# A change to a kernel

A Trainium2 kernel in raw Bass. Each change is traced through the code before it is run; then its result is given, and at the end why.

## The inputs

From the reference program:

~~~python
D_MODEL = 1024
BATCH = 1
SEQ = 256
DEPTH = 1
D_MIX = D_MODEL
D_POOL = D_MIX // 2
D_ATTN = D_MIX - D_POOL
POOL_WINDOWS = (2, 4, 8, 16)
N_POOL_GROUPS = len(POOL_WINDOWS)
POOL_GROUP_DIM = D_POOL // N_POOL_GROUPS
HEAD_DIM = 64
N_HEADS = D_ATTN // HEAD_DIM
DILATION_PAIRS = ((128, 1), (512, 4), (2048, 16))
Q_BLOCK = 128
D_PROJ_IN = D_POOL + 3 * D_ATTN
D_FF = 2816
N_MOD = 9
EPS = 1e-6
DEPTH_2 = 2
N_MIXERS = 2
N_HEADS_2 = D_MODEL // HEAD_DIM
MIX_WIDTH = N_HEADS_2 * HEAD_DIM
N_KV_A = max(1, N_HEADS_2 // 8)
N_KV_B = max(1, N_HEADS_2 // 4)
WINDOW = 128
MOBA_BLOCK = 256
MOBA_TOPK = 3
MOBA_Q_CHUNK = 16
ROPE_THETA = 10000.0
NORM_EPS = 1e-5
NEG = -1e30
N_LAYERS_A = (DEPTH_2 + 1) // 2
N_LAYERS_B = DEPTH_2 // 2
IN_A = 2 * MIX_WIDTH + 2 * N_KV_A * HEAD_DIM
IN_B = 2 * MIX_WIDTH + 2 * N_KV_B * HEAD_DIM
_drawn_inputs = setup_inputs
def setup_inputs(seed=0):
    out = dict(first_inputs(seed))
    for name, value in second_inputs(seed + 1).items():
        if name != "x":
            out[name + "_2"] = value
    return out
def setup_inputs(seed=0):
    import zlib
    import numpy as np
    out = dict(_drawn_inputs(seed))
    spreads = {}
    factors = {'b_ada': 2.69,
     'g_ffn1': 7.367,
     'g_mix': 4.872,
     'pool_scale': 5.284,
     'g_ffn2': 7.279,
     'norm_g_2': 8.0,
     'sinks_a_2': 5.317,
     'final_g_2': 2.943}
    for name, (base, spread) in spreads.items():
        noise = np.random.default_rng([zlib.crc32(name.encode()), seed]).standard_normal(out[name].shape)
        drawn = base * np.exp(spread * noise) if base else spread * noise
        out[name] = jnp.asarray(drawn.astype(out[name].dtype))
    for name, factor in factors.items():
        out[name] = (out[name] * factor).astype(out[name].dtype)
    return out
~~~

## The kernel

This version passes the check below. Parts that the changes do not touch are left out, as marked.

~~~python
from contextlib import ExitStack
import numpy as np
import concourse.bass as bass
from concourse import mybir
F32 = mybir.dt.float32
F32R = mybir.dt.float32r
ALU = mybir.AluOpType
ACT = mybir.ActivationFunctionType
AX_X = mybir.AxisListType.X
P = 128
S = 256
D = 1024
DC = D // P
F = 2816
UC = 256
UNIT = DC * UC
FB = F // UC
NS = 3
# ... lines 19 to 22 left out
MOD_UNITS = 9 * D // UC
MOD_START = 2 * D // UC
SW = 384
C_IDENT, C_ROT, C_DIST, C_MULT, C_WIN, C_CAUSAL = 0, 128, 256, 640, 1024, 1408
C_COS, C_SIN, C_COUNT, C_END = 1792, 2048, 2304, 2368
# ... lines 28 to 50 left out
    return out
MIX_NORM = {"pool": 1, "window": 4, "causal": 5}
# ... lines 53 to 67 stand in the diff
            for i in range(1, 4):
                order += [f"Q{i}", f"TPV{i - 1}", "ROTQ", f"Z{i}", f"SC{i}"]
# ... lines 70 to 109 left out
        for st, after in zip(steps, steps[1:]):
            st["next"] = after
        if name == "pool":
            u += 3 * FB
        plans[name] = steps
# ... lines 115 to 137 stand in the diff
RESIDUAL = {1: 0, 2: 1, 3: 2, 5: 3}
def build(nc, x, c, w_ada, b_ada, g_ffn1, w1_gate, w1_up, w1_down, g_mix, w_in, w_pool, pool_scale, w_out,
          g_ffn2, w2_gate, w2_up, w2_down, g_final, norm_g_2, w_in_a_2, sinks_a_2, w_in_b_2, w_out_2,
          final_g_2, shape_consts, out):
    with ExitStack() as ctx:
        def sb(name, shape, dt=F32):
            return ctx.enter_context(nc.sbuf_tensor(name, shape, dt))
        def sem(name):
            return ctx.enter_context(nc.semaphore(name))
        raw = sb("raw", [P, NS, UNIT])
        whi = sb("whi", [P, NS, UNIT], F32R)
        wlo = sb("wlo", [P, NS, UNIT], F32R)
        ada = sb("ada", [P, 2, DC, UC])
        macc = sb("macc", [P, 2, UC])
        hT = sb("hT", [P, DC, S])
# ... lines 153 to 156 left out
        sq = sb("sq", [P, 4, S])
        tn = sb("tn", [P, 4, S])
        std = sb("std", [P, S])
        rstd = sb("rstd", [P, S])
        xo = sb("xo", [P, 2, D])
        hhi = sb("hhi", [P, 2, S], F32R)
        hlo = sb("hlo", [P, 2, S], F32R)
        kraw = sb("kraw", [P, 2, S])
        kd = sb("kd", [P, 4, S])
        qraw = sb("qraw", [P, 2, S])
# ... lines 167 to 175 stand in the diff
        ones = sb("ones", [P, P])
        wpool = sb("wpool", [P, 4, P])
        biasT = sb("biasT", [P, 72])
        gainT = sb("gainT", [P, 60])
        cpad = sb("cpad", [P, DC, 32])
# ... lines 181 to 192 left out
        den = sb("den", [P, 4, 2])
        esink = sb("esink", [P, 4, 2])
# ... lines 195 to 200 stand in the diff
        stat = ctx.enter_context(nc.psum_tensor("stat", [P, 512], F32))
        tp = [tp0, acc[2]]
        rot_ps = sc[0]
        out_acc = {1: [acc[0], acc[1]] * 2, 3: [acc[1], acc[0]] * 2, "last": [acc[1], acc[0], acc[2], acc[3]]}
# ... lines 205 to 213 stand in the diff
        rcol_ps = stat[:, S + 8:S + 10]
        plain_sq = [tmp[:, m, 0:S] for m in range(4)] + [pw[:, m, 0:S] for m in range(2)] + [og[:, m] for m in range(2)]
        sz_flat, q_flat = sz[:, :, :].rearrange("p b n -> p (b n)"), qraw[:, :, :].rearrange("p b n -> p (b n)")
        tn_flat = tn[:, :, :].rearrange("p b n -> p (b n)")
        alibi_at = [alibi[:, 0], alibi[:, 1], fgain[:, 0:SW], fgain[:, SW:2 * SW], sz_flat[:, 0:SW], q_flat[:, 0:SW],
# ... lines 219 to 225 stand in the diff
        rotation = consts[:, C_ROT:C_ROT + P]
        cos2 = cos_r.unsqueeze(1).to_broadcast([P, 2, S])
# ... lines 228 to 230 left out
        hidden = tmp[:, 2:4, 0:S]
        hid_hi = [hhi, yhi[:, 0:2]]
# ... lines 233 to 242 stand in the diff
        ffn_used = sem("ffn_used")
        consts_in = sem("consts_in")
        wpool_in = sem("wpool_in")
        tables_in = sem("tables_in")
# ... lines 247 to 250 left out
        row_done = sem("row_done")
        ada_in = [sem(f"ada_in{s}") for s in range(3)]
        set_done = sem("set_done")
        rows_t = sem("rows_t")
# ... lines 255 to 263 stand in the diff
        sq_done = sem("sq_done")
        sqs_done = sem("sqs_done")
        ss_done = sem("ss_done")
        std_done = sem("std_done")
        cols_done = sem("cols_done")
# ... lines 269 to 279 left out
        nlo_done = sem("nlo_done")
# ... lines 281 to 295 left out
        sm_read = sem("sm_read")
# ... lines 297 to 316 left out
        block = ctx.enter_context(nc.Block())
# ... lines 318 to 323 left out
        w_ada_v = by_chunk(w_ada[0])
# ... lines 325 to 342 left out
        def _(sp):
            def load_unit(u, view, add=0, reps=None):
                if u >= NS or reps is not None:
# ... lines 346 to 367 stand in the diff
            sp.dma_start(rowsB[0:8, :], g_ffn1.rearrange("a (k p) -> (a k) p", p=P)).then_inc(rows_in, 16)
            sp.dma_start(rowsA, b_ada.rearrange("a (k p) -> (a k) p", p=P)).then_inc(rows_in, 16)
            for n in range(8):
# ... lines 371 to 374 left out
                k, col = n % 4, START_QUADS[n // 4] * UC
# ... lines 376 to 378 left out
            for f in range(2):
                base = FFN_UNIT[f]
                gate, up, down = ffn_w[f]
# ... lines 382 to 388 stand in the diff
                    sp.dma_start(sinks[:, :], sinks_a_2.to_broadcast([P, 16])).then_inc(late_in, 16)
                first = f == 0
                if first:
                    sp.wait_ge(row_done, 6)
                    load_unit(2, gate[:, :, UC:2 * UC])
                    load_unit(3, up[:, :, UC:2 * UC])
                    sp.wait_ge(row_done, MOD_START)
# ... lines 396 to 425 stand in the diff
                            continue
                        n = st["i"] if st["kind"] != "OUTB" else 0
                        if st["kind"] in ("OUTB", "OUT"):
                            load_unit(st["u"], out_w[name][:, :, n * UC:(n + 1) * UC])
                        else:
                            at = first_col[name][st["kind"]] + n * UC
# ... lines 432 to 440 left out
        def _(pool):
            steps = [0]
            def link(ins):
# ... lines 444 to 453 stand in the diff
                    if m > 1:
                        pool.wait_ge(sqs_done, 3 * (k - 1) + m - 1)
                    first = sq[:, 0] if m == 1 else std[:, :]
                    nc.gpsimd.tensor_tensor(std[:, :], first, sq[:, m], ALU.add).then_inc(sqs_done, 1)
# ... lines 458 to 468 stand in the diff
                nc.gpsimd.tensor_tensor(alibi_at[h], alibi_at[h], consts[:, C_MULT:C_MULT + SW],
                                        ALU.add).then_inc(alibi_done, 1)
            def pooling(g):
                src = tmp[:, g]
# ... lines 473 to 496 left out
            pool.wait_ge(nlo_done, DC * (tnum[1] + 1))
            bias(6)
# ... lines 499 to 506 stand in the diff
                ins = nc.gpsimd.tensor_tensor(plain_sq[0], plain_sq[0], plain_sq[m], ALU.add)
# ... lines 508 to 512 left out
        def _(act):
            def high(u, reps=None, by=None):
# ... lines 515 to 517 left out
                act.wait_ge(landed[u % NS], n + 16 * reps if reps is not None else n)
                nc.scalar.activation(whi[:, u % NS], raw[:, u % NS], ACT.Copy).then_inc(hi_done, 1)
# ... lines 520 to 531 stand in the diff
                nc.scalar.activation(junk[:, n:n + 1], tiny[:, 0:1], ACT.Sqrt)
            def deviation(k):
                act.wait_ge(ss_done, DC + 5 * k)
# ... lines 535 to 775 left out
            load_exp()
# ... lines 777 to 785 stand in the diff
            ffn(1)
            high(FFN_UNIT[1] + 3 * FB + 2)
# ... lines 788 to 801 left out
        def _(dve):
            steps = [0]
            def link(ins):
                steps[0] += 1
                ins.then_inc(dve_step, 1)
                dve.wait_ge(dve_step, steps[0])
            def low(u, reps=None):
                if u >= UNITS:
                    return
# ... lines 811 to 816 stand in the diff
                    bank = acc[m // 2] if k in (1, 3) else out_acc[RESIDUAL[k]][m // 2]
# ... lines 818 to 820 left out
                    else:
                        gate = mod[:, 40 + m:41 + m] if k == 2 else gate_h[:, k // 2, m:m + 1]
                        ins = nc.vector.scalar_tensor_tensor(out=hT[:, m], in0=upd, scalar=gate, in1=hT[:, m],
                                                             op0=ALU.mult, op1=ALU.add)
                    ins.then_inc(res_done, 1)
            def inverse_deviation(k):
# ... lines 827 to 841 stand in the diff
                            dve.wait_ge(nlo_done, DC * tnum[k] + m - 3)
                        nc.vector.scalar_tensor_tensor(out=tn[:, m % 4], in0=hT[:, m], scalar=norm_gain(k, m),
                                                       in1=rstd[:, :], op0=ALU.mult, op1=ALU.mult).then_inc(t_done, 1)
# ... lines 845 to 864 left out
            def plain_inverse():
                dve.wait_ge(plain_std, 1)
                link(nc.vector.reciprocal(rstd3, std[:, :]))
            def first_output(chunks):
# ... lines 869 to 890 stand in the diff
                nc.vector.tensor_tensor(mod[:, cols], ps[:, 0:2 * count], biasT[:, cols],
                                        ALU.add).then_inc(mod_done, count)
            def coefficient(k, lo=0, up=8):
                return nc.vector.scalar_tensor_tensor(
                    out=coefA[:, k, lo:up], in0=mod[:, 24 * k + 8 + lo:24 * k + 8 + up], scalar=1.0,
                    in1=gainT[:, gain_col[k] + lo:gain_col[k] + up], op0=ALU.add, op1=ALU.mult)
            def start_copy(q):
                dve.wait_ge(row_done, 4 * q + 4)
                nc.vector.tensor_copy(macc[:, q], row_ps[q][:, 0:UC]).then_inc(macc_done, 1)
            def start_out(q):
                dve.wait_ge(mod_cols, q + 1)
                cols = slice(2 * START_QUADS[q], 2 * START_QUADS[q] + 8)
# ... lines 903 to 919 stand in the diff
            def job(st):
                if st["kind"] == "W":
                    dve.wait_ge(yhi_done, st["y"] + 1)
# ... lines 923 to 929 stand in the diff
            def rope(st):
                one = st["mixer"] == "window" and st["kind"] == "ROTK"
# ... lines 932 to 998 left out
                    ins = nc.vector.tensor_tensor(xo[:, b, cols], out_acc["last"][j][:, b * S:(b + 1) * S], fgain[:, cols],
                                                  ALU.mult)
                ins.then_inc(gained, 1)
            def mixer(name):
                before, query = None, None
                for st in PLANS[name]:
# ... lines 1005 to 1056 left out
                    elif kind in ("OUTB", "OUT"):
                        if name != "causal":
                            residual(MIX_NORM[name] + 1, range(2 * st["i"], 2 * st["i"] + 2))
# ... lines 1060 to 1077 stand in the diff
                pair = acc[st["p"] % 2][:, :].rearrange("p (b n) -> p b n", b=2)
                nc.vector.tensor_tensor(pair, pair, rstd2, ALU.mult).then_inc(zr_done, 1)
            def gate(st):
# ... lines 1081 to 1084 left out
            def ffn(f):
                base, n0 = FFN_UNIT[f], FB * f
                done = (FB * 3 - 1) * f
                up_ps = sc[1][:, :].rearrange("p (b n) -> p b n", b=2)
                def hidden_product(i, reps=None):
                    add = reps if reps is not None else 0
                    dve.wait_ge(silu_done, n0 + i + 1 + add)
                    if n0 + i > 0:
                        dve.wait_ge(hlo_done, n0 + i + add)
                    nc.vector.tensor_tensor(hidden, silu_g, up_ps, ALU.mult).then_inc(hid_done, 1)
                def hidden_low(i, reps=None, buf=0):
                    dve.wait_ge(hhi_done, n0 + i + 1 + (reps if reps is not None else 0))
                    nc.vector.tensor_tensor(hid_lo[buf][:, :, :], hidden, hid_hi[buf][:, :, :].bitcast(F32),
                                            ALU.subtract).then_inc(hlo_done, 1)
                low(base + 3)
                dve.wait_ge(ffn_used, done + 2)
                hidden_product(0)
# ... lines 1102 to 1126 stand in the diff
                dve.wait_ge(ffn_used, 3 * n + done + 4)
                hidden_product(n + 1)
                hidden_low(n + 1, buf=1)
                low(u + 4)
# ... lines 1131 to 1137 stand in the diff
                    mod_out(8, mod1_ps, 4)
                    dve.wait_ge(mod_done, 12)
# ... lines 1140 to 1142 left out
                else:
                    for m in range(DC):
                        residual(3, (m,))
                        if m:
# ... lines 1147 to 1154 stand in the diff
            nc.vector.memset(tiny[:, 0:1], EPS1)
            nc.vector.memset(tiny[:, 1:2], EPS2)
# ... lines 1157 to 1180 left out
            for m in range(DC):
                dve.wait_ge(nhi_done, m + 1)
                nc.vector.scalar_tensor_tensor(out=nlo[:, m], in0=vp[:, m], scalar=norm_shift(0, m),
                                               in1=nhi[:, m].bitcast(F32), op0=ALU.add,
                                               op1=ALU.subtract).then_inc(nlo_done, 1)
            low(1)
# ... lines 1187 to 1192 stand in the diff
            normalise(2)
            low(FFN_UNIT[1] + 2)
# ... lines 1195 to 1213 left out
        def _(pe):
            mm = nc.tensor.matmul
# ... lines 1216 to 1219 left out
            def sum_squares(k, m, first, last=False):
                if m is None:
# ... lines 1222 to 1228 stand in the diff
                    sum_squares(k, None, True)
                elif n == 7:
                    sum_squares(k, 4, False)
                    sum_squares(k, 5, False)
            def sums_after(k):
# ... lines 1234 to 1244 stand in the diff
                q, k = n // 4, n % 4
                for i in range(2):
                    for g in range(4):
                        ins = mm(row_ps[q][32 * g:32 * g + 32, 0:UC], cpad[:, 2 * k + i, :],
# ... lines 1249 to 1275 stand in the diff
                ins.then_inc(mod_cols, 1)
            def start_sums(q):
                pe.wait_ge(macc_done, q + 1)
                select_sums(q, start_ps[q])
            def project(bank, slot, k=None, chunks=(0, 1), over=range(DC)):
                hi, lo = rows8(whi, slot), rows8(wlo, slot)
                order = [(m, ch) for m in chunks for ch in range(DC)]
                if k is not None:
                    order = [(m, ch) for ch in over for m in chunks]
# ... lines 1285 to 1303 left out
            def job(st):
# ... lines 1305 to 1339 left out
                    ins = project(bank, u % NS, chunks=(1,))
# ... lines 1341 to 1348 stand in the diff
                elif kind == "Z":
# ... lines 1350 to 1485 left out
            def out_step(st, before, part):
# ... lines 1487 to 1530 left out
                else:
                    if j >= 2:
                        pe.wait_ge(res_done, DC * k + 2 * (j - 1))
                    for m in range(2):
# ... lines 1535 to 1540 stand in the diff
                    kind = st["kind"]
                    if st.get("job"):
                        job(st)
                    elif kind == "OUTC":
                        part = st
# ... lines 1546 to 1559 left out
                    elif kind == "TPV":
                        attend(st, before["kind"] == "Q")
# ... lines 1562 to 1577 stand in the diff
                def gate(u, i, reps=None, norm=None):
                    add = reps if reps is not None else 0
                    pe.wait_ge(lo_done, u + 1 + 3 * add)
# ... lines 1581 to 1583 left out
                def up(u, i, reps=None):
                    add = reps if reps is not None else 0
# ... lines 1586 to 1606 left out
                for m, ins in down(base + 4, 0):
                    if m == DC - 1:
                        ins.then_inc(ffn_used, 1)
                with pe.Fori(1, FB - 1) as j:
                    gate(base + 2, 1, reps=j)
                    up(base + 3, 1, reps=j)
# ... lines 1613 to 1639 stand in the diff
            nc.tensor.transpose(sc[0][:, 128:188], rowsB, ident[0:60, 0:60]).then_inc(rows_t, 1)
            pe.wait_ge(x_in, 16)
            for m in range(DC):
                for b in range(2):
                    at = (m % 2) * S + b * P
# ... lines 1645 to 1669 left out
    done = 0
    for name in ("pool", "window", "causal"):
        for st in PLANS[name]:
# ... lines 1673 to 1695 left out
~~~

## The check

Each version is built for the chip and then run in the instruction-level simulator with its race detector on. The run must end, and the outputs must be finite and agree with the reference within bounds. A version can fail by a data race, a semaphore race, a deadlock, NaN or inf, wrong values, a read of memory that it has not written, or a refusal by the build. The simulator fills memory that was never written with NaN and refuses most reads of bytes that still belong to an earlier tile.

## Change 1, to the kernel above

~~~diff
--- before.py
+++ after.py
@@ -53,15 +53,14 @@
 STAT = {4: 3, 5: 4}
 def mixer_plan():
     u, p, r, h, g, y, z = 3 * FB, 0, 0, 0, 0, 0, 0
-    mods = 20
+    mods = 28
     plans = {}
     for name in ("pool", "window", "causal"):
         steps = []
         first_job, first_head, first_pair, first_y, first_rot = p, h, g, y, r
         if name == "pool":
-            order = ["U0", "ROW22", "U1", "ROW23", "K0", "MOD20", "ROW24", "K1", "ROW25", "V0", "ROW26", "Q0",
-                     "ROW27", "W0", "W1", "MOD24", "V1", "SC0", "Q1", "TPV0", "SC1", "OUTA", "OUTC", "TPV1", "OUTB",
-                     "ROW28", "OUT1", "ROW29", "OUT2", "ROW30", "OUT3", "MOD28"]
+            order = ["U0", "ROW31", "U1", "K0", "MOD28", "K1", "V0", "Q0", "W0", "W1", "V1", "SC0", "Q1", "TPV0",
+                     "SC1", "OUTA", "OUTC", "TPV1", "OUTB", "OUT1", "OUT2", "OUT3"]
         else:
             order = ["KV0", "ROTK", "Q0"] if name == "window" else ["K0", "Q0", "ROTK", "V0"]
             order += ["ROTQ", "Z0", "SC0"]
@@ -115,23 +114,17 @@
     assert u == 3 * FB + 12 + 3 * FB + 13 + 14
     return plans, u
 PLANS, UNITS = mixer_plan()
-BY_ROWS = range(19, 32)
-ADA_SLOT = {a: 1 if 9 <= a < 19 else a % 2 for a in range(MOD_START, MOD_UNITS)}
-ADA_SLOT.update({a: (0, 2, 1)[(a - 19) % 3] for a in BY_ROWS})
-def macc_slot(a):
-    return a - 10 if 10 <= a < 19 else a - 34 if a >= 34 else None
+BY_ROWS = range(28, 36)
+CHAINED = range(8, 28)
+ADA_SLOT = {a: (a - 8) % 3 for a in range(MOD_START, MOD_UNITS)}
 def ada_landings(a):
-    return 16 * sum(ADA_SLOT[n] == ADA_SLOT[a] for n in range(MOD_START, a + 1))
-def products(a):
-    return sum(n not in BY_ROWS for n in range(MOD_START, a + 1))
-FIRST_QUAD = 20
-def quad(a):
-    return (a - FIRST_QUAD) // 4
+    return 16 * ((a - 8) // 3 + 1)
+def rows_upto(a):
+    return MOD_START + a - 28
+def chained_upto(a):
+    return 2 * (a - 8)
 def sums_upto(a):
-    return a - 6 if a <= FIRST_QUAD else a - 15
-SUMS_AHEAD = 14
-def slot_before(a):
-    return max([n for n in range(MOD_START, a) if ADA_SLOT[n] == ADA_SLOT[a]], default=-1)
+    return a - 6 if a <= 28 else 23 if a <= 32 else 24
 START_QUADS = (4, 0)
 FFN_UNIT = (0, 3 * FB + 12)
 FFN_NORM = (0, 2)
@@ -167,9 +160,8 @@
         qT = sb("qT", [P, 2, S])
         vp = sb("vp", [P, 10, UC])
         sz = sb("sz", [P, 2, S])
-        probT = sb("probT", [P, 2, SW])
+        out_prob = sb("out_prob", [P, 2 * S + 2 * SW])
         alibi = sb("alibi", [P, 2, SW])
-        og = sb("og", [P, 2, S])
         yhi = sb("yhi", [P, DC, S], F32R)
         ylo = sb("ylo", [P, DC, S], F32R)
         consts = sb("consts", [P, C_END])
@@ -195,6 +187,8 @@
         rden = sb("rden", [P, 4, 2])
         fss = sb("fss", [P, 2, 4])
         fst = sb("fst", [P, 3, 2])
+        og = out_prob[:, 0:2 * S].rearrange("p (b n) -> p b n", b=2)
+        probT = out_prob[:, 2 * S:].rearrange("p (b n) -> p b n", b=2)
         acc = [ctx.enter_context(nc.psum_tensor(f"acc{i}", [P, 512], F32)) for i in range(4)]
         sc = [ctx.enter_context(nc.psum_tensor(f"sc{i}", [P, 512], F32)) for i in range(2)]
         tp0 = ctx.enter_context(nc.psum_tensor("tp0", [P, 512], F32))
@@ -205,9 +199,9 @@
         o_ps = [acc[3], stat]
         ss_ps = stat[:, 0:S]
         mod1_ps, mod2_ps, mod3_ps = stat[:, S:S + 8], sc[0][:, 0:16], acc[3][:, 0:8]
+        mod4_ps = sc[0][:, 16:32]
         row_ps = acc[0:2]
-        late_row_ps = [acc[2], tp0]
-        quad_ps = [acc[2], tp0, acc[2]]
+        quad_ps = tp0
         start_ps = [tp0, acc[2]]
         rope_c, rope_s = tn[:, 0:2], tn[:, 2:4]
         cos_r, sin_r, rstd3 = sq[:, 0], sq[:, 1], sq[:, 2]
@@ -219,7 +213,9 @@
                     tn_flat[:, 0:SW], tn_flat[:, SW:2 * SW]]
         vv = vp[:, 0:4, :].rearrange("p (b k) n -> p b (k n)", b=2)
         prob = vp[:, 4:10, :].rearrange("p k n -> p (k n)").rearrange("p (s n) -> p s n", s=4)
-        sums_at = vp[:, :, :].rearrange("p k n -> p (k n)")
+        chain_at = [vp[:, 0:4].rearrange("p k n -> p (k n)"), vp[:, 4:8].rearrange("p k n -> p (k n)"),
+                    tn[:, :, :].rearrange("p k n -> p (k n)"), kd[:, :, :].rearrange("p k n -> p (k n)"),
+                    out_prob[:, 0:4 * UC]]
         rowsA = kd[0:72, 0, 0:P]
         rowsB = kd[0:60, 1, 0:P]
         ident = consts[:, C_IDENT:C_IDENT + P]
@@ -233,10 +229,9 @@
         hid_lo = [hlo, ylo[:, 0:2]]
         start_slots = [raw[:, n, :].rearrange("p (c n) -> p c n", c=2) for n in (1, 2)] + [
             ada[:, n].rearrange("p c n -> p (c n)").rearrange("p (c n) -> p c n", c=2) for n in range(2)]
-        ada_at = [ada[:, 0], ada[:, 1], xo[:, :, :].rearrange("p b n -> p (b n)").rearrange("p (c n) -> p c n", c=DC)]
         quad_at = [t.rearrange("p c n -> p (c n)").rearrange("p (c n) -> p c n", c=2) for t in (ada[:, 0], ada[:, 1])]
         quad_at.append(xo[:, :, :])
-        c_mul = cpad[:, :, 0:1].to_broadcast([P, DC, UC])
+        late_sq = [kraw[:, 0], kraw[:, 1], qT[:, 0], qT[:, 1]]
         landed = [sem(f"landed{s}") for s in range(NS)]
         hi_done = sem("hi_done")
         lo_done = sem("lo_done")
@@ -255,9 +250,8 @@
         gains_done = sem("gains_done")
         c_done = sem("c_done")
         x_t = sem("x_t")
-        prod_done = sem("prod_done")
+        chained = sem("chained")
         macc_done = sem("macc_done")
-        halved = sem("halved")
         mod_cols = sem("mod_cols")
         mod_done = sem("mod_done")
         res_done = sem("res_done")
@@ -346,22 +340,17 @@
                     sp.wait_ge(lo_done, u - NS + 1 + (3 * reps if reps is not None else 0))
                 sp.dma_start(raw[:, u % NS, :].rearrange("p (c n) -> p c n", c=view.shape[1]),
                              view).then_inc(landed[u % NS], 16)
-            def load_ada(a, reps=None):
-                col = a * UC if reps is None else reps * UC + a * UC
-                last = slot_before(a)
+            def load_ada(a):
+                q, k, last = (a - 8) // 4, a % 4, a - 3
                 if last in BY_ROWS:
-                    sp.wait_ge(row_done, MOD_START + last - 19 + 1)
-                elif last >= 0:
-                    sp.wait_ge(macc_done, sums_upto(last + 1) + (reps if reps is not None else 0))
+                    sp.wait_ge(row_done, rows_upto(last + 1))
+                elif last in CHAINED:
+                    sp.wait_ge(chained, chained_upto(last + 1))
                 elif ADA_SLOT[a] == 2:
                     sp.wait_ge(x_t, DC)
-                if FIRST_QUAD <= a < 32:
-                    q, k = quad(a), a % 4
-                    col = (FIRST_QUAD + 4 * q) * UC
-                    sp.dma_start(quad_at[ADA_SLOT[a]], w_ada_v[:, 2 * k:2 * k + 2, col:col + 4 * UC]
-                                 ).then_inc(ada_in[ADA_SLOT[a]], 16)
-                    return
-                sp.dma_start(ada_at[ADA_SLOT[a]], w_ada_v[:, :, bass.ds(col, UC)]).then_inc(ada_in[ADA_SLOT[a]], 16)
+                col = (8 + 4 * q) * UC
+                sp.dma_start(quad_at[ADA_SLOT[a]], w_ada_v[:, 2 * k:2 * k + 2, col:col + 4 * UC]
+                             ).then_inc(ada_in[ADA_SLOT[a]], 16)
             sp.dma_start(xo[:, :, :], x[0].rearrange("(b p) n -> p b n", p=P)).then_inc(x_in, 16)
             sp.dma_start(consts[:, 0:P], shape_consts[:, 0:P]).then_inc(consts_in, 16)
             sp.dma_start(rowsB[52:60, :], c.rearrange("a (k p) -> (a k) p", p=P)).then_inc(rows_in, 16)
@@ -382,7 +371,6 @@
                 if f == 1:
                     load_unit(base, gate[:, :, 0:UC])
                     load_unit(base + 1, up[:, :, 0:UC])
-                    load_ada(31)
                     sp.wait_ge(sm_read, 4)
                     sp.dma_start(fgain[:, :], final_g_2.rearrange("(a n) -> a n", a=1).to_broadcast([P, D])
                                  ).then_inc(late_in, 16)
@@ -396,30 +384,30 @@
                     load_ada(8)
                     load_ada(9)
                     load_unit(4, down[:, 0:2, :])
-                for start, end in ((1, 4), (4, FB - 1)) if first else ((0, 1), (1, 4), (4, FB - 1)):
-                    with sp.Fori(start, end) as j:
+                    for j in range(1, FB - 1):
                         u = base + 2
-                        load_unit(u, gate[:, :, bass.ds(j * UC + UC, UC)], reps=j)
-                        load_unit(u + 1, up[:, :, bass.ds(j * UC + UC, UC)], reps=j)
-                        load_unit(u + 2, down[:, bass.ds(j * 2, 2), :], reps=j)
-                        if first:
-                            load_ada(10, reps=j - 1)
-                    if end == 4 and first:
-                        sp.dma_start(consts[:, P:C_END], shape_consts[:, P:C_END]).then_inc(tables_in, 16)
-                        load_ada(19)
-                        load_ada(20)
-                    elif end == 1:
-                        load_ada(32)
-                        load_ada(33)
-                    elif end == 4:
-                        load_ada(34)
-                        load_ada(35)
+                        load_unit(u, gate[:, :, (j + 1) * UC:(j + 2) * UC], reps=j)
+                        load_ada(8 + 2 * j)
+                        load_unit(u + 1, up[:, :, (j + 1) * UC:(j + 2) * UC], reps=j)
+                        load_unit(u + 2, down[:, 2 * j:2 * j + 2, :], reps=j)
+                        load_ada(9 + 2 * j)
+                        if j == 3:
+                            sp.dma_start(consts[:, P:C_END], shape_consts[:, P:C_END]).then_inc(tables_in, 16)
+                    load_ada(28)
+                else:
+                    for start, end in ((0, 1), (1, FB - 1)):
+                        with sp.Fori(start, end) as j:
+                            u = base + 2
+                            load_unit(u, gate[:, :, bass.ds(j * UC + UC, UC)], reps=j)
+                            load_unit(u + 1, up[:, :, bass.ds(j * UC + UC, UC)], reps=j)
+                            load_unit(u + 2, down[:, bass.ds(j * 2, 2), :], reps=j)
+                        if end == 1:
+                            load_ada(35)
                 load_unit(base + 32, down[:, 2 * (FB - 1):2 * FB, :])
                 if first:
                     sp.dma_start(wpool[:, :, :], w_pool[0].rearrange("g c d -> c g d")).then_inc(wpool_in, 16)
-                    ada_after = {3 * FB: (21,), 3 * FB + 2: (22,), 3 * FB + 3: (23,), 3 * FB + 4: (24,), 3 * FB + 5: (25,),
-                                 3 * FB + 6: (26,), 3 * FB + 7: (27,), 3 * FB + 8: (28,), 3 * FB + 9: (29,),
-                                 3 * FB + 10: (30,)}
+                    ada_after = {3 * FB: (29,), 3 * FB + 1: (30,), 3 * FB + 2: (31,), 3 * FB + 4: (32,), 3 * FB + 5: (33,),
+                                 3 * FB + 6: (34,)}
                 for name in ("pool",) if first else ("window", "causal"):
                     for st in PLANS[name]:
                         if "u" not in st or st["kind"] in ("OUTA", "OUTC"):
@@ -444,10 +432,6 @@
                 steps[0] += 1
                 ins.then_inc(pool_step, 1)
                 pool.wait_ge(pool_step, steps[0])
-            def product(a, reps=None):
-                to = ada[:, ADA_SLOT[a]]
-                pool.wait_ge(ada_in[ADA_SLOT[a]], ada_landings(a) + (16 * reps if reps is not None else 0))
-                nc.gpsimd.tensor_tensor(to, to, c_mul, ALU.mult).then_inc(prod_done, 1)
             def add_squares(k):
                 for m in range(1, 4):
                     pool.wait_ge(sq_done, DC * k + m + 1)
@@ -458,11 +442,6 @@
             nc.gpsimd.memset(ones[:, :], 1.0).then_inc(set_done, 1)
             nc.gpsimd.memset(pw[:, :, :], 0.0).then_inc(set_done, 1)
             nc.gpsimd.memset(cpad[:, :, :], 0.0).then_inc(set_done, 1)
-            pool.wait_ge(c_done, 1)
-            product(8)
-            product(9)
-            with pool.Fori(0, FB - 2) as j:
-                product(10, reps=j)
             def bias(h):
                 slope = 2.0 ** (-8.0 * (h + 1) / 8)
                 link(nc.gpsimd.tensor_scalar(alibi_at[h], consts[:, C_DIST:C_DIST + SW], -slope, None, ALU.mult))
@@ -499,8 +478,6 @@
             bias(7)
             add_squares(2)
             pool.wait_ge(nlo_done, DC * (tnum[2] + 1))
-            for a in range(32, MOD_UNITS):
-                product(a)
             add_squares(3)
             pool.wait_ge(plain_done, DC)
             for m in range(1, DC):
@@ -520,12 +497,12 @@
             def squares(k, chunks=range(DC)):
                 for m in chunks:
                     act.wait_ge(res_done, DC * k + m + 1)
-                    if m >= 4:
-                        if k == 0:
-                            act.wait_ge(ss_done, m - 3)
-                        else:
-                            act.wait_ge(sqs_done, 3 * (k - 1) + max(m - 4, 1))
-                    nc.scalar.activation(sq[:, m % 4], hT[:, m], ACT.Square).then_inc(sq_done, 1)
+                    to = late_sq[m - 4] if k == 1 and m >= 4 else sq[:, m % 4]
+                    if m >= 4 and k == 0:
+                        act.wait_ge(ss_done, m - 3)
+                    elif m >= 4 and k > 1:
+                        act.wait_ge(sqs_done, 3 * (k - 1) + max(m - 4, 1))
+                    nc.scalar.activation(to, hT[:, m], ACT.Square).then_inc(sq_done, 1)
             def load_exp():
                 nc.scalar.activation(junk[:, 6:7], tiny[:, 0:1], ACT.Exp)
             def load_sqrt(n):
@@ -777,9 +754,6 @@
             high(FFN_UNIT[0] + 3 * FB + 2)
             mixer("pool")
             deviation(2)
-            act.wait_ge(row_done, MOD_START + 31 - 19 + 1)
-            act.wait_ge(mod_cols, SUMS_AHEAD + 1)
-            nc.scalar.activation(macc[:, 0], quad_ps[2][:, 0:UC], ACT.Copy).then_inc(macc_done, 1)
             norm_high(2)
             nc.scalar.activation(junk[:, 6:7], tiny[:, 0:1], ACT.Silu)
             high(FFN_UNIT[1] + 2)
@@ -811,6 +785,14 @@
                 dve.wait_ge(hi_done, u + 1 + (3 * reps if reps is not None else 0))
                 nc.vector.tensor_tensor(wlo[:, u % NS], raw[:, u % NS], whi[:, u % NS].bitcast(F32),
                                         ALU.subtract).then_inc(lo_done, 1)
+            def low_half(u, i):
+                if i == 0:
+                    dve.wait_ge(hi_done, u + 1)
+                at = slice(i * UNIT // 2, (i + 1) * UNIT // 2)
+                ins = nc.vector.tensor_tensor(wlo[:, u % NS, at], raw[:, u % NS, at], whi[:, u % NS, at].bitcast(F32),
+                                              ALU.subtract)
+                if i:
+                    ins.then_inc(lo_done, 1)
             def residual(k, chunks=range(DC)):
                 for m in chunks:
                     dve.wait_ge(delta, DC * RESIDUAL[k] + 2 * (m // 2) + 2)
@@ -827,15 +809,14 @@
                 dve.wait_ge(std_done, k + 1)
                 link(nc.vector.reciprocal(rstd[:, :], std[:, :]))
             def normalise(k):
-                inverse_deviation(k)
                 if k == 1:
                     mod_out(12, mod2_ps, 8)
                     dve.wait_ge(mod_done, 20)
-                    link(coefficient(1))
-                elif k == 2:
-                    quad_out(2, mod2_ps)
+                else:
                     dve.wait_ge(mod_done, 32)
-                    link(coefficient(2))
+                coefficient(k).then_inc(cols_done, 1)
+                inverse_deviation(k)
+                dve.wait_ge(cols_done, k + 1)
                 for m in range(DC + 1):
                     if m < DC:
                         if m >= 4:
@@ -869,22 +850,19 @@
                 for m in chunks:
                     nc.vector.scalar_tensor_tensor(out=hT[:, m], in0=hT[:, m], scalar=gainT[:, gain_col[3] + m:gain_col[3] + m + 1],
                                                    in1=rstd3, op0=ALU.mult, op1=ALU.mult).then_inc(res_done, 1)
-            def reduce_products(a, reps=None):
-                add = reps if reps is not None else 0
-                dve.wait_ge(prod_done, products(a) + add)
-                slot = macc_slot(a)
-                if slot is None:
-                    dve.wait_ge(mod_cols, a - 7 if a < 19 else SUMS_AHEAD + 3)
-                    to = macc[:, a % 2]
-                else:
-                    to = sums_at[:, slot * UC:(slot + 1) * UC] if reps is None else sums_at[:, bass.ds(reps * UC + slot * UC, UC)]
-                part = ada[:, ADA_SLOT[a]]
-                n = 2 * (a - 8 if a < 19 else a - 21)
-                nc.vector.tensor_tensor(part[:, 0:4], part[:, 0:4], part[:, 4:8], ALU.add).then_inc(halved, 1)
-                dve.wait_ge(halved, n + 1 + 2 * add)
-                nc.vector.tensor_tensor(part[:, 0:2], part[:, 0:2], part[:, 2:4], ALU.add).then_inc(halved, 1)
-                dve.wait_ge(halved, n + 2 + 2 * add)
-                nc.vector.tensor_tensor(to, part[:, 0], part[:, 1], ALU.add).then_inc(macc_done, 1)
+            def chain(a, i):
+                q, k, n = (a - 8) // 4, a % 4, chained_upto(a) + i
+                if i == 0:
+                    dve.wait_ge(ada_in[ADA_SLOT[a]], ada_landings(a))
+                if n == 0:
+                    dve.wait_ge(nlo_done, DC)
+                to, w, col = chain_at[q], quad_at[ADA_SLOT[a]][:, i], cpad[:, 2 * k + i, 0:1]
+                if k == 0 and i == 0:
+                    nc.vector.tensor_scalar(to, w, col, None, ALU.mult).then_inc(chained, 1)
+                else:
+                    dve.wait_ge(chained, n)
+                    nc.vector.scalar_tensor_tensor(out=to, in0=w, scalar=col, in1=to, op0=ALU.mult,
+                                                   op1=ALU.add).then_inc(chained, 1)
             def mod_out(a, ps, count=2):
                 dve.wait_ge(mod_cols, sums_upto(a + count))
                 cols = slice(2 * a, 2 * (a + count))
@@ -903,17 +881,12 @@
                 nc.vector.tensor_tensor(mod[:, cols].rearrange("p (g b) -> p g b", b=2),
                                         start_ps[q][:, 0:8].rearrange("p (b g) -> p g b", b=2),
                                         biasT[:, cols].rearrange("p (g b) -> p g b", b=2), ALU.add).then_inc(mod_done, 4)
-            def copy_late_row(a):
-                dve.wait_ge(row_done, MOD_START + a - 19 + 1)
-                dve.wait_ge(mod_cols, a - 15)
-                nc.vector.tensor_copy(macc[:, a % 2], late_row_ps[a % 2][:, 0:UC]).then_inc(macc_done, 1)
-            def copy_quad(q):
-                dve.wait_ge(row_done, MOD_START + 4 * q + 5)
-                dve.wait_ge(mod_cols, SUMS_AHEAD)
-                nc.vector.tensor_copy(macc[:, q % 2], quad_ps[q][:, 0:UC]).then_inc(macc_done, 1)
-            def quad_out(q, ps):
-                dve.wait_ge(mod_cols, SUMS_AHEAD + q + 1)
-                cols = slice(40 + 8 * q, 48 + 8 * q)
+            def copy_quad(a):
+                dve.wait_ge(row_done, rows_upto(a + 4))
+                nc.vector.tensor_copy(macc[:, (a // 4 + 1) % 2], quad_ps[:, 0:UC]).then_inc(macc_done, 1)
+            def quad_out(a, ps):
+                dve.wait_ge(mod_cols, sums_upto(a + 4))
+                cols = slice(2 * a, 2 * a + 8)
                 nc.vector.tensor_tensor(mod[:, cols].rearrange("p (g b) -> p g b", b=2),
                                         ps[:, 0:8].rearrange("p (b g) -> p g b", b=2),
                                         biasT[:, cols].rearrange("p (g b) -> p g b", b=2), ALU.add).then_inc(mod_done, 4)
@@ -923,7 +896,7 @@
                     i = st["i"]
                     nc.vector.tensor_tensor(ylo[:, 2 * i:2 * i + 2], kraw[:, :, :], yhi[:, 2 * i:2 * i + 2].bitcast(F32),
                                             ALU.subtract).then_inc(ylo_done, 1)
-                elif st["kind"] == "Q" and st["next"]["kind"] in ("TPV", "ROTK", "ROTQ", "ROW") or st["next"]["kind"] == "SC":
+                elif st["kind"] == "Q" and st["next"]["kind"] in ("TPV", "ROTK", "ROTQ") or st["next"]["kind"] == "SC":
                     pass
                 else:
                     low(st["u"] + NS)
@@ -1060,18 +1033,18 @@
                         if name == "window":
                             input_low(5, 2 * st["i"])
                             input_low(5, 2 * st["i"] + 1)
-                        if name == "causal" or st["i"] < 2 or st["i"] == 2 and name == "pool":
+                        if name == "causal" or st["i"] < 2:
                             low(st["u"] + NS)
                         elif name == "window" and st["i"] == 3:
                             low(st["u"] - 1 + NS)
+                        elif name == "pool":
+                            low_half(st["u"] - (st["i"] == 3) + NS, st["i"] - 2)
                         if name == "causal" and st["i"] < 3:
                             final_gain(st["i"])
-                    elif kind == "ROW" and st["i"] % 4 == 3:
-                        copy_quad(quad(st["i"]))
-                        if before["kind"] == "Q":
-                            low(before["u"] + NS)
-                    elif kind == "MOD" and st["i"] < 28:
-                        quad_out(quad(st["i"]), mod3_ps)
+                    elif kind == "ROW":
+                        copy_quad(28)
+                    elif kind == "MOD":
+                        quad_out(28, mod3_ps)
                     before = st
             def scale_z(st):
                 dve.wait_ge(job_done, st["p"] + 1)
@@ -1102,25 +1075,29 @@
                 low(base + 4)
                 hidden_low(0)
                 if f == 0:
-                    reduce_products(8)
-                    reduce_products(9)
-                for start, end in ((0, FB - 2),) if f == 0 else ((0, 2), (2, 6), (6, FB - 2)):
-                    with dve.Fori(start, end) as j:
-                        u = base + 2
-                        low(u + 3, reps=j)
-                        dve.wait_ge(ffn_used, 3 * j + (done + 4))
-                        hidden_product(1, reps=j)
-                        low(u + 4, reps=j)
-                        hidden_low(1, reps=j)
-                        low(u + 5, reps=j)
-                        if f == 0:
-                            reduce_products(10, reps=j)
-                    if end == 2:
-                        reduce_products(32)
-                        reduce_products(33)
-                    elif end == 6:
-                        reduce_products(34)
-                        reduce_products(35)
+                    for i in range(4):
+                        chain(8 + i // 2, i % 2)
+                def block(j, units=()):
+                    u = base + 2
+                    low(u + 3, reps=j)
+                    dve.wait_ge(ffn_used, 3 * j + (done + 4))
+                    hidden_product(1, reps=j)
+                    low(u + 4, reps=j)
+                    if units:
+                        chain(units[0], 0)
+                    hidden_low(1, reps=j)
+                    if units:
+                        chain(units[0], 1)
+                    low(u + 5, reps=j)
+                    if units:
+                        chain(units[1], 0)
+                        chain(units[1], 1)
+                if f == 0:
+                    for j in range(FB - 2):
+                        block(j, (10 + 2 * j, 11 + 2 * j))
+                else:
+                    with dve.Fori(0, FB - 2) as j:
+                        block(j)
                 n = FB - 2
                 u = base + 2 + 3 * n
                 low(u + 3)
@@ -1131,7 +1108,8 @@
                 if f == 0:
                     low(u + 5)
                 if f == 1:
-                    mod_out(32, mod1_ps, 4)
+                    copy_quad(32)
+                    quad_out(32, mod1_ps)
                     dve.wait_ge(mod_done, MOD_UNITS)
                     link(nc.vector.tensor_scalar(gate_h[:, 1], mod[:, 64:72], 0.5, None, ALU.mult))
                 else:
@@ -1147,8 +1125,6 @@
                             input_low(4, m - 1)
                     input_low(4, DC - 1)
                     low(u + 5)
-                if f == 0:
-                    copy_late_row(19)
             link(nc.vector.memset(select[:, :], 0.0))
             for g in range(4):
                 link(nc.vector.memset(select[32 * g:32 * g + 32, g:g + 1], 1.0))
@@ -1187,6 +1163,7 @@
             low(2)
             ffn(0)
             normalise(1)
+            mod_out(20, mod4_ps, 8)
             low(FFN_UNIT[0] + 3 * FB + 2)
             dve.wait_ge(tables_in, 16)
             mixer("pool")
@@ -1222,7 +1199,7 @@
                     pe.wait_ge(sqs_done, 3 * k)
                 else:
                     pe.wait_ge(sq_done, DC * k + m + 1)
-                src = std[:, :] if m is None else sq[:, m % 4]
+                src = std[:, :] if m is None else late_sq[m - 4] if k == 1 else sq[:, m % 4]
                 mm(ss_ps, ones[:, :], src, start=first, stop=last).then_inc(ss_done, 1)
             def sums_within(k, n):
                 if n == 6:
@@ -1234,11 +1211,11 @@
                 sum_squares(k, 6, False)
                 sum_squares(k, 7, False, True)
             def mod_sum(a, to):
-                pe.wait_ge(macc_done, sums_upto(a + 1))
-                slot = macc_slot(a)
-                sums = macc[:, a % 2] if slot is None else vp[:, slot]
+                q, k = (a - 8) // 4, a % 4
+                pe.wait_ge(chained, chained_upto(8 + 4 * (q + 1)))
                 for n in range(2):
-                    ins = mm(to[:, n:n + 1], sums[:, n * P:(n + 1) * P], ones[:, 0:1], start=True, stop=True)
+                    at = k * UC + n * P
+                    ins = mm(to[:, n:n + 1], chain_at[q][:, at:at + P], ones[:, 0:1], start=True, stop=True)
                 ins.then_inc(mod_cols, 1)
             def ada_rows(n):
                 pe.wait_ge(ada0_in[n % 4], 16 * (n // 4 + 1))
@@ -1249,27 +1226,20 @@
                                  start_slots[n % 4][:, i, g * UC:(g + 1) * UC], start=k == 0 and i == 0,
                                  stop=k == 3 and i == 1, skip_group_check=True)
                 ins.then_inc(row_done, 1)
-            def late_rows(a):
+            def quad_rows(a):
+                k = a % 4
                 pe.wait_ge(ada_in[ADA_SLOT[a]], ada_landings(a))
-                pe.wait_ge(macc_done, sums_upto(a - 1))
-                for ch in range(DC):
-                    part = slice(32 * (ch % 4), 32 * (ch % 4) + 32)
-                    ins = mm(late_row_ps[a % 2][part, 0:UC], cpad[:, ch, :], ada_at[ADA_SLOT[a]][:, ch, :], start=ch < 4,
-                             stop=ch >= 4, skip_group_check=True)
-                ins.then_inc(row_done, 1)
-            def quad_rows(a):
-                q, k = quad(a), a % 4
-                pe.wait_ge(ada_in[ADA_SLOT[a]], ada_landings(a))
-                pe.wait_ge(macc_done, SUMS_AHEAD + q)
+                if a == 32:
+                    pe.wait_ge(macc_done, 3)
                 for n in range(2):
                     for g in range(4):
-                        ins = mm(quad_ps[q][32 * g:32 * g + 32, 0:UC], cpad[:, 2 * k + n, :],
+                        ins = mm(quad_ps[32 * g:32 * g + 32, 0:UC], cpad[:, 2 * k + n, :],
                                  quad_at[ADA_SLOT[a]][:, n, g * UC:(g + 1) * UC], start=k == 0 and n == 0,
                                  stop=k == 3 and n == 1, skip_group_check=True)
                 ins.then_inc(row_done, 1)
-            def quad_sums(q, to):
-                pe.wait_ge(macc_done, SUMS_AHEAD + q + 1)
-                select_sums(q % 2, to)
+            def quad_sums(a, to):
+                pe.wait_ge(macc_done, 3 if a == 28 else 4)
+                select_sums((a // 4 + 1) % 2, to)
             def select_sums(n, to):
                 for b in range(2):
                     ins = mm(to[:, 4 * b:4 * b + 4], macc[:, n, b * P:(b + 1) * P], select[:, :], start=True, stop=True)
@@ -1341,8 +1311,7 @@
                 elif kind == "Q" and st["next"]["kind"] == "TPV":
                     project(bank, u % NS, chunks=(0,))
                     if st["mixer"] == "pool":
-                        pe.wait_ge(macc_done, SUMS_AHEAD + 2)
-                        pe.wait_ge(mod_done, 28)
+                        pe.wait_ge(mod_done, 32)
                     transposes(st["next"], 0)
                     transposes(st["next"], 1)
                     ins = project(bank, u % NS, chunks=(1,))
@@ -1535,6 +1504,10 @@
                         out_product(st, j, m, range(DC), True, True).then_inc(delta, 1)
                         if k == 2:
                             sums_within(k, 2 * j + m)
+                    if k == 2 and j == 3:
+                        sums_after(k)
+                        for a in (32, 33, 34):
+                            quad_rows(a)
             def mixer(name):
                 before, part = None, None
                 for st in PLANS[name]:
@@ -1562,16 +1535,9 @@
                     elif kind in ("OUTA", "OUTB", "OUT"):
                         out_step(st, before, part)
                     elif kind == "ROW":
-                        quad_rows(st["i"])
+                        quad_rows(31)
                     elif kind == "MOD":
-                        ps = mod3_ps
-                        if st["i"] == 28:
-                            sums_after(2)
-                            quad_rows(31)
-                            pe.wait_ge(sm_read, st["h"])
-                            ps = mod2_ps
-                        pe.wait_ge(mod_done, st["i"])
-                        quad_sums(quad(st["i"]), ps)
+                        quad_sums(28, mod3_ps)
                     before = st
             def ffn(f):
                 base, n0, k = FFN_UNIT[f], FB * f, FFN_NORM[f]
@@ -1613,27 +1579,29 @@
                     for m, ins in down(base + 4, 0, reps=j):
                         if m == DC - 1:
                             ins.then_inc(ffn_used, 1)
-                first_unit = 8 if f == 0 else 32
-                for n in range(4):
-                    mod_sum(first_unit + n, mod1_ps[:, 2 * n:2 * n + 2])
+                if f == 0:
+                    for n in range(4):
+                        mod_sum(8 + n, mod1_ps[:, 2 * n:2 * n + 2])
+                else:
+                    quad_rows(35)
                 for m, ins in down(base + 32, FB - 1, buf=1):
                     ins.then_inc(delta, 1)
                     if f == 0 and m in (1, 3, 5):
                         n = m // 2
                         mod_sum(12 + n, mod2_ps[:, 2 * n:2 * n + 2])
+                    if f == 1 and m == 1:
+                        quad_sums(32, mod1_ps)
                 if f == 0:
+                    for n in range(3, 8):
+                        mod_sum(12 + n, mod2_ps[:, 2 * n:2 * n + 2])
+                    for m in (4, 5, 6, 7, None):
+                        sum_squares(1, m, m == 4, m is None)
                     pe.wait_ge(mod_done, 12)
-                    late_rows(19)
-                    sum_squares(1, None, True)
-                    sum_squares(1, 4, False)
-                    sum_squares(1, 5, False)
-                    sums_after(1)
-                    for n in range(3, 7):
-                        mod_sum(12 + n, mod2_ps[:, 2 * n:2 * n + 2])
-                    mod_sum(19, mod2_ps[:, 14:16])
-                    pe.wait_ge(res_done, DC * 1 + 6)
-                    quad_rows(20)
-                    quad_rows(21)
+                    quad_rows(28)
+                    for n in range(8):
+                        mod_sum(20 + n, mod4_ps[:, 2 * n:2 * n + 2])
+                    quad_rows(29)
+                    quad_rows(30)
             pe.wait_ge(consts_in, 16)
             pe.wait_ge(rows_in, 128)
             nc.tensor.transpose(sc[0][:, 0:72], rowsA, ident[0:72, 0:72]).then_inc(rows_t, 1)
~~~

### Trace

1. The diff, in order.
- Plan: `mods = 28`, and the pool order keeps one ROW (31) and one MOD (28).
- Tables: `ADA_SLOT = (a-8)%3`, `CHAINED` 8..27, `BY_ROWS` 28..35, and new counts.
- Buffers: `og` and `probT` become views of `out_prob`. `chain_at` lies on vp, tn, kd and out_prob. `late_sq` lies on kraw and qT.
- PSUM: `mod4_ps = sc[0][:, 16:32]`, and `quad_ps = tp0`.
- Semaphores: `chained` replaces `prod_done` and `halved`.
- Sync: every ada unit is loaded as a quad, and the first FFN's loop is unrolled.
- Pool: `product` is removed.
- ACT: late squares go to `late_sq`, and the row copy is removed.
- DVE: `low_half`, `chain`, `copy_quad`, `quad_out`, and a `normalise` on `cols_done`.
- PE: `mod_sum` reads `chain_at`. `quad_rows` and `quad_sums` move, as do the k=1 sums of squares.

2. Ada loads. Units 8, 9, 10 take slots 0, 1, 2.
- Unit 10 waits `x_t` 8, because xo holds x.
- Unit 11 waits `chained >= chained_upto(9) = 2`, which is unit 8's two increments.
- Middle trip: unit 20 waits 20, unit 17's end. Unit 28 waits 36, unit 25's end.
- Unit 31 waits `row_done` 9, unit 32 waits 10, unit 34 waits 12, unit 35 waits 13. There were 8 start rows, so these mean 28, 29, 31 and 32 were read.
- Landings: unit 29 expects 16·8 on slot 0, and slot 0 had 8,11,14,17,20,23,26,29. Unit 35 expects 160, the tenth on slot 0.

The counts agree.

3. Can sync and DVE block each other? DVE block j runs low(5+3j), low(6+3j), chain(10+2j), low(7+3j), chain(11+2j). Sync loads 5+3j, ada 10+2j, 6+3j, 7+3j, ada 11+2j. Ada 10+2j needs unit 7+2j chained, which is block j-2. Ada 11+2j needs unit 8+2j, which is block j-1. At j=8 these are units 26 and 27, and then 28 needs block 7. Nothing waits on its own block.

4. `chain` arithmetic. `to, w, col = chain_at[q], quad_at[...][:, i], cpad[:, 2 * k + i, 0:1]`: 1024 columns each, with a `[P,1]` fp32 scalar, all SBUF. The DMA brings chunks 2k and 2k+1, matching the scalar. Every accumulating link waits `chained >= n`, so the same-engine read-after-write that the Trainium skill's VectorE page warns of is guarded. `mod_sum` takes columns `k*UC+n*P` after all eight links of its quad. The values are right.

5. Are the borrowed buffers free? The first chain waits `nlo_done` 8, ending the first norm's use of vp. The remaining mod_sums precede the pool jobs on PE, whose matmuls complete in program order. For vp, kd and out_prob this rests on consumers in left-out lines waiting for those jobs; tn is rewritten earlier, in `normalise(1)`, behind the wait of `mod_out(12, mod2_ps, 8)` for `mod_cols` 14.

6. Late squares. ACT writes kraw/qT for m=4..7, and `sum_squares` waits `sq_done` 13..16 and reads `late_sq[m - 4]`. The None term waits `sqs_done` 3. Five increments give `ss_done` 13, which is `DC + 5*k`. This closes.

7. Modulation counts. `mod_done` runs 8, 12, 20, 28, 32, 36. `mod_cols` runs 2 at the start, 14 after unit 19, 22 after unit 27, then 23 and 24, as `sums_upto` says. `macc_done` 3 is the copy of quad 28 into macc[0], and 4 is quad 32 into macc[1]. The matching selectors are (28//4+1)%2=0 and 1. `cols_done >= k+1` assumes one earlier increment; its site is left out.

8. The new orders of loads and rows. PE's `quad_rows(29)` and `(30)` need loads behind units 33 and 34, which need lo of 30 and 31, both from block 8 or earlier. Unit 35 needs lo 32, made in the FFN tail, before ada 31. Ada 34 needs row 31. Ada 35 waits for row 32, issued at OUT3. `copy_quad(32)` waits 16, which arrives when PE does `quad_rows(35)` before the last down. No cycle appears.

9. `low_half`. OUT2 is unit 43, so half 0 of 46 waits `hi_done` 47. OUT3 is 44, minus 1 plus 3 = 46, half 1, with the increment. Unit 47 has its own `low`. Q0's next is now W0, so it takes `low(41)` in the job itself. The sequence stays whole.

10. PSUM by bank, with stat first. `mod_out(8, mod1_ps, 4)` reads stat while `sum_squares(1, 4)` writes stat columns 0..255, and that sum now stands above `pe.wait_ge(mod_done, 12)`. The printed tail waits `mod_done` 12 right after `mod_out(8)`; assuming the left-out lines put `residual(1)` after it, `sq_done` 13 follows that read and this closes. tp0: units 32..34 wait `macc_done` 3, so quad 28 has been copied out. acc[3] for `mod3_ps` follows the last residual through `sq_done` 16.

11. sc[0]. `mod2_ps` is columns 0..15 and `mod4_ps` is columns 16..31 of the same 2 KiB bank, on all 128 partitions. DVE in `normalise(1)` executes `mod_out(12, mod2_ps, 8)`, reading sc[0] once `mod_cols` reaches 14. PE's increment to 14 comes from `mod_sum(19)`. PE then runs the sums of squares, `pe.wait_ge(mod_done, 12)`, `quad_rows(28)`, and `mod_sum(20 + n, mod4_ps...)`, which writes sc[0]. Does any PE wait require `mod_done` 20? The squares depend on residuals, which precede `normalise(1)`. `sqs_done` 3 depends on squares. `quad_rows(28)` waits only a DMA. `mod_sum(20)` waits `chained` 32, reached in the FFN loop. None follows the DVE read. After its residuals DVE still has `low(34)`, a 2048-element pass, before reading. So the read and the writes are unordered.

12. The Trainium skill's PSUM page says a TensorE write and a VectorE read in one bank × quadrant collide even on disjoint columns, and that the hardware does not arbitrate. The bytes differ, so a purely address-based detector would stay silent. The values would be right there, since `first_mm` clears bits, not data. The later read of `mod4_ps` waits 22 and is followed by `copy_quad(28)`, which PE awaits before reusing sc[0].

13. Weighing. Slots, counts, deadlock and values close as far as printed. The one fault that the printed lines show is the unordered pair on bank sc[0]: PE's `mod_sum(20..27)` against DVE's `mod_out(12)`. It is met at the end of the first FFN. Whether it is reported depends on bank-level checking or actual overlap, so a pass remains possible. The forecast is a data race by PSUM bank conflict.

Verdict before the run: it fails with a data race (chance of passing: 46 in 100).

### Result

The version failed with a data race.

~~~text
PsumBankConflict: PSUM bank conflict (core 0): PE WRITE(sc0) and the earlier DVE READ(sc0) both use PSUM bank 4, partitions 0-31, and nothing orders them: the earlier instruction is DVE instruction #151 and engine PE is only synchronized with DVE instructions through #150.
Prior Instruction I-1583 : DVE TensorTensor out=[dt.float32@mod_set+24:[[72, 128], [1, 16]]] in=[dt.float32@sc0_set:[[512, 128], [1, 16]], dt.float32@biasT_set+24:[[72, 128], [1, 16]]] op=AluOpType.add  update:S[mod_done]+=8
Current Instruction I-3146 :  PE Matmult wait:S[chained]>=32 out=[dt.float32@sc0_set+16:[[512, 128], [1, 1]]] in=[dt.float32@ones_set:[[128, 128], [1, 1]], dt.float32@kd_set:[[1024, 128], [1, 128]]] start_tensor_calc=True stop_tensor_calc=True tile_size=(128, 128) tile_position=(0, 0) 
Prior Instruction Traceback:
  File
~~~

## Trying a fix

Step 11 found it. The later instruction, PE's write of `sc0` at column 16, is `mod_sum(20, ...)` behind `chained` 32; the earlier, DVE #151, is `mod_out(12, mod2_ps, 8)` adding 8 to `mod_done`. PE knows DVE only through #150. It must wait for `mod_done` 20.

~~~diff
--- before.py
+++ after.py
@@ -1599,4 +1599,5 @@
                     pe.wait_ge(mod_done, 12)
                     quad_rows(28)
+                    pe.wait_ge(mod_done, 20)
                     for n in range(8):
                         mod_sum(20 + n, mod4_ps[:, 2 * n:2 * n + 2])
~~~

`mod_done` reaches 20 only when the read of `mod2_ps` has completed, so all eight sums into `mod4_ps` follow it. That read needs `mod_cols` 14, which PE posts before the new wait, and the increment to 28 needs `mod_cols` 22, which PE posts after it. No cycle or semaphore race should arise. The remaining risk is a second fault in the borrowed buffers or a bank whose reuse rests on left-out lines. Chance of passing: 80 in 100.

The patched version passed the check.

The run confirms that the added wait orders the bank and hides no second fault that the check reports; the patched version was not run on a chip. The patch cures the fault. It gives up the overlap of `mod_sum(20)` to `mod_sum(27)`, and of `quad_rows(29)` and `quad_rows(30)` behind them, with that read. `quad_rows(28)` stays ahead of the wait. No other place needs mending in the printed lines.

## Why change 1 failed

The rule is in the Trainium skill's PSUM page: a TensorE write and a VectorE read must not meet in one bank × quadrant, even on disjoint columns. The first kernel had no `mod4_ps`: after its wait for `mod_done` 12 it wrote into `sc[0]` only sums that the read itself awaited, and `quad_rows(20)` went to `acc[2]`.

A chip would be harmed if the two overlap: PSUM_COLLISION and mostly wrong data for the reader (not run).

The trace in hindsight. The forecast was right, and by the true cause. Step 11 decided it. One remark in step 11 is false: in the first FFN `low(34)` is the `low(u + 5)` under `if f == 0:`, which stands before `mod_out(8, mod1_ps, 4)` and so before the residuals that step 10 places after it, not between them and the read. The verdict does not rest on it. The result settles the doubt of steps 12 and 13: the checker works by bank and by ordering, since it reports columns 0 to 15 against column 16 as unordered. Step 5 rested on consumers in left-out lines, step 7 on an unseen first `cols_done` increment, and step 10 on the assumed place of `residual(1)`; the patched version keeps these parts and passes.

To carry over. When a change puts a new PSUM view into columns of a bank already in use, check that the new TensorE writes and every access of another engine to the same bank and quadrant are ordered, whichever comes first. Where the writes come after, as here, a wait must follow the completion of the other engine's last access, directly or through a chain of waits; a count that is raised before that access does not do it.
